# A change to a kernel

A Trainium2 kernel in Tile. Each change is traced through the code before it is run; then its result is given, and at the end why.

## The reference

~~~python
import numpy as np
def setup_inputs():
    batch, c, h, w = (16, 64, 64, 64)
    window_size = 8
    stride = 4
    return {'x': np.random.randn(batch, c, h, w).astype(np.float32), 'window_size': window_size, 'stride': stride}
def reference(x: np.ndarray, window_size: int, stride: int) -> np.ndarray:
    batch, c, h, w = x.shape
    n_h = (h - window_size) // stride + 1
    n_w = (w - window_size) // stride + 1
    result = np.zeros((batch, n_h, n_w, c, window_size, window_size), dtype=np.float32)
    for i in range(n_h):
        for j in range(n_w):
            h_start = i * stride
            w_start = j * stride
            result[:, i, j] = x[:, :, h_start:h_start + window_size, w_start:w_start + window_size].copy()
    return result
import numpy as _np_drawn
_drawn = setup_inputs
def setup_inputs():
    _np_drawn.random.seed(192896458)
    return _drawn()
~~~

## The kernel

This version passes the check below.

~~~python
from contextlib import ExitStack
import concourse.bass as bass
import concourse.tile as tile
from concourse import bass_utils, mybir
from concourse._compat import with_exitstack
@with_exitstack
def kernel_body(
    ctx: ExitStack,
    tc: tile.TileContext,
    x: bass.AP,
    window_size: int,
    stride: int,
    out: bass.AP,
):
    nc = tc.nc
    P = nc.NUM_PARTITIONS
    B, C, H, W = x.shape
    Bo, NH, NW, Co, WSo, WSo2 = out.shape
    WS = int(window_size)
    ST = int(stride)
    assert Bo == B and Co == C and WSo == WS and WSo2 == WS
    f32 = mybir.dt.float32
    i32 = mybir.dt.int32
    ALU = mybir.AluOpType
    CH = 2
    HQ = P // (B * CH)
    CL = C // CH
    RB = H // HQ
    NSLOT = RB // ST
    NWIN = NH * NW
    CFREE = C * WS * WS
    HP = P // CH
    YB = 8
    NY = B // YB
    QP = YB * HQ
    assert HQ == 4 and WS == 2 * ST and QP == 32 and NSLOT == 4
    lpool = ctx.enter_context(tc.tile_pool(name="lpool", bufs=1))
    ipool = ctx.enter_context(tc.tile_pool(name="ipool", bufs=1))
    gpool = ctx.enter_context(tc.tile_pool(name="gpool", bufs=1))
    L = lpool.tile([P, CL, RB, W], f32)
    x_v = x.rearrange("(y b) (ch cl) (hq r) w -> ch y hq b cl (r w)", y=NY, ch=CH, hq=HQ)
    SMALL, HWP = 4, 6
    def load(eng, ch, y, q, c0, c1):
        p0 = ch * HP + y * QP + q
        eng.dma_start(out=L[p0 : p0 + QP - HQ + 1 : HQ, c0:c1, :, :], in_=x_v[ch, y, q, :, c0:c1, :])
    def itile(name):
        return ipool.tile([P, 1], i32, name=name)
    pi, tb, tq, tc_, th, idx, idx_y0, idx_y1, idx_lo, idx_hi = (
        itile(n) for n in ("pi", "tb", "tq", "tc", "th", "idx", "idx_y0", "idx_y1", "idx_lo", "idx_hi")
    )
    FAR = float(2 * B * NWIN)
    nc.gpsimd.iota(pi[:, :], pattern=[[0, 1]], base=0, channel_multiplier=1)
    def bits(d, shift, mask):
        nc.vector.tensor_scalar(out=d[:, :], in0=pi[:, :], scalar1=shift, scalar2=mask, op0=ALU.logical_shift_right, op1=ALU.bitwise_and)
    def mul(d, a, m):
        nc.vector.tensor_scalar(out=d[:, :], in0=a[:, :], scalar1=float(m), scalar2=None, op0=ALU.mult)
    def tt(d, a, b, op):
        nc.vector.tensor_tensor(out=d[:, :], in0=a[:, :], in1=b[:, :], op=op)
    bits(tb, 2, B - 1)
    bits(tq, 0, HQ - 1)
    bits(tc_, 6, 1)
    mul(tb, tb, NWIN)
    mul(th, tq, NSLOT * NW)
    tt(tb, tb, th, ALU.add)
    mul(th, tc_, NW)
    tt(idx, tb, th, ALU.add)
    bits(th, 5, 1)
    mul(idx_y0, th, 1 - YB * NWIN)
    tt(idx_y0, idx_y0, idx, ALU.add)
    nc.vector.tensor_scalar(out=idx_y1[:, :], in0=idx_y0[:, :], scalar1=float(YB * NWIN), scalar2=None, op0=ALU.add)
    nc.vector.tensor_scalar(out=tq[:, :], in0=tq[:, :], scalar1=float(HQ - 1), scalar2=FAR, op0=ALU.is_equal, op1=ALU.mult)
    tt(th, tc_, tq, ALU.mult)
    tt(idx_hi, idx, th, ALU.add)
    nc.vector.tensor_scalar(out=tc_[:, :], in0=tc_[:, :], scalar1=-1.0, scalar2=1.0, op0=ALU.mult, op1=ALU.add)
    tt(th, tc_, tq, ALU.mult)
    tt(idx_lo, tb, th, ALU.add)
    mul(th, tc_, NW)
    tt(idx_lo, idx_lo, th, ALU.add)
    NG = 4
    GF = C * WS * WS
    GG = gpool.tile([P, NG, GF], f32)
    G = [GG[:, n].rearrange("p (c r w) -> p c r w", c=C, r=WS) for n in range(NG)]
    TC = GF // (RB * W)
    FC = NG * TC // CH
    S = [GG[:, ch * NG // CH : (ch + 1) * NG // CH].rearrange("p n f -> p (n f)").rearrange("p (c r w) -> p c r w", c=FC, r=RB) for ch in range(CH)]
    x_b = x.rearrange("b (ch cl) (hq r) w -> ch hq b cl (r w)", ch=CH, hq=HQ)
    for q in range(HQ):
        for ch in range(CH):
            s = S[ch][QP + q : QP + q + (B - 1) * HQ + 1 : HQ]
            (nc.scalar, nc.sync)[ch].dma_start(out=s, in_=x_b[ch, q, :, 0:FC, :])
    for y in range(NY):
        for q in range(HQ):
            hw = y * HQ + q < HWP
            if hw:
                load(nc.sync, 0, y, q, FC + SMALL, CL)
            load(nc.gpsimd, 0, y, q, FC, FC + SMALL if hw else CL)
            load(nc.gpsimd, 1, y, q, FC, CL)
    PC = TC // 2
    first = [(0, ch, c) for ch in range(CH) for c in range(0, FC, PC)]
    then = [(1, ch, c) for ch in range(CH) for c in range(0, FC, PC)]
    for n, (y, ch, c) in enumerate(first + then):
        f = slice(QP + y * QP, QP + (y + 1) * QP)
        d = slice(ch * HP + y * QP, ch * HP + (y + 1) * QP)
        copy = nc.vector.tensor_copy if n % 3 else nc.scalar.copy
        tc.keep_in_program_order(copy(out=L[d, c : c + PC, :, :], in_=S[ch][f, c : c + PC]))
    o_v = out.rearrange("b i j c r w -> (b i j) (c r w)")
    nxt = [min(p + 1, 31) for p in range(32)]
    o_q = out.rearrange("b i j c r w -> i j b (c r w)")
    def free(st):
        tc.declare_no_dep(st.ins, group="stores", reason="each store writes rows of its own")
        tc.add_to_no_dep_group("stores", st.ins)
    def scatter(g, ix, j, s):
        st = nc.gpsimd.indirect_dma_start(
            out=o_v,
            out_offset=bass.IndirectOffsetOnAxis(ap=ix[:, 0:1], axis=0),
            in_=g.rearrange("p c r w -> p (c r w)"),
            in_offset=None,
            element_offset=(s * NW + j) * CFREE,
            bounds_check=B * NWIN - 1,
            oob_is_err=False,
        )
        free(st)
    def fill(g, half, s, j, lo, n, copies):
        d = slice(half * HP + lo, half * HP + lo + n)
        cols = slice(j * ST, j * ST + WS)
        for ch in (half, 1 - half):
            f = slice(ch * HP + lo, ch * HP + lo + n)
            cs = slice(ch * CL, (ch + 1) * CL)
            copy = copies[ch != half]
            if s < NSLOT - 1:
                copy(out=g[d, cs, :, :], in_=L[f, :, s * ST : s * ST + WS, cols])
            else:
                copy(out=g[d, cs, 0:ST, :], in_=L[f, :, s * ST : RB, cols])
                nc.vector.stream_shuffle(out=g[d, cs, ST:WS, :], in_=L[f, :, 0:ST, cols], mask=nxt)
    act, dve = nc.scalar.copy, nc.vector.tensor_copy
    same = list(range(32))
    def shf(out, in_):
        nc.vector.stream_shuffle(out=out, in_=in_, mask=same)
    def split(k, other):
        def both(out, in_):
            act(out=out[:, 0:k], in_=in_[:, 0:k])
            other(out=out[:, k:], in_=in_[:, k:])
        return both
    mix = split(CL // 4, shf)
    EARLY = 3
    ACT_C = 12
    at = 0
    def tile_():
        nonlocal at
        at += 1
        return G[(at - 1) % NG]
    def part(y, j):
        g = tile_()
        order = [(d, ch) for ch in range(CH) for d in range(P // QP)]
        for n, (d, ch) in enumerate(order):
            s, dj = d // NY, d % NY
            cols = slice((j + dj) * ST, (j + dj) * ST + WS)
            f = (ch * NY + y) * QP
            tc.keep_in_program_order(
                (act if n % 3 == 0 else dve)(
                    out=g[d * QP : (d + 1) * QP, ch * CL : (ch + 1) * CL, :, :],
                    in_=L[f : f + QP, :, s * ST : s * ST + WS, cols],
                )
            )
        scatter(g, (idx_y0, idx_y1)[y], j, 0)
    crossed = 0
    def unit(j, s, copies=(shf, mix)):
        nonlocal crossed
        g = tile_()
        if s == 0:
            fill(g, 0, 0, j, 0, HP, (act, copies[0]))
            fill(g, 1, 1, j, 0, HP, (act, copies[1]))
            scatter(g, idx, j, s)
        else:
            turn = 1 - crossed % 2
            crossed += 1
            fill(g, turn, s, j, 0, HP, (act, act))
            fill(g, 1 - turn, s + 1, j, 0, HP, (shf, mix))
            scatter(g, (idx_hi, idx_lo)[turn], j, s)
    for n in range(EARLY):
        part(0, 2 * n)
    plain = [(j, 0) for j in range(2 * EARLY, NW - 1)]
    cross = [(j, 2) for j in range(NW)]
    for n in range(EARLY):
        unit(*plain.pop(0), (dve, dve))
        part(1, 2 * n)
    while plain:
        for w in cross[:3]:
            unit(*w)
        cross = cross[3:]
        unit(*plain.pop(0), *([] if len(plain) else [(split(ACT_C, shf), split(ACT_C, dve))]))
    o_e = out.rearrange("b i j c r w -> j b i (c r w)")
    j = NW - 1
    for s in range(2):
        g = tile_()
        cols = slice(j * ST, j * ST + WS)
        for y in range(NY):
            d = slice(QP + y * QP, QP + (y + 1) * QP)
            for ch in range(CH):
                f = slice(ch * HP + y * QP, ch * HP + (y + 1) * QP)
                for c0, c1, copy in ((0, ACT_C, act), (ACT_C, CL, dve)):
                    copy(out=g[d, ch * CL + c0 : ch * CL + c1, :, :], in_=L[f, c0:c1, s * ST : s * ST + WS, cols])
        g_q = g.rearrange("p c r w -> p (c r w)")
        free(nc.sync.dma_start(out=o_e[j, :, s : s + (HQ - 1) * NSLOT + 1 : NSLOT], in_=g_q[QP : QP + HP]))
_INS = ['x', 'window_size', 'stride']
_OUTS = [((16, 15, 15, 64, 8, 8), 'float32')]
_NUMBERS = {'window_size': 8, 'stride': 4}
def kernel(**inputs):
    import numpy as _np
    import concourse.bacc as _bacc
    import concourse.tile as _tile
    from concourse import mybir as _mybir
    from concourse.bass_utils import run_bass_kernel_spmd as _run
    nc = _bacc.Bacc("TRN2", target_bir_lowering=False, num_devices=1)
    arrays, args = {}, []
    for name in _INS:
        if name in _NUMBERS:
            args.append(_NUMBERS[name])
            continue
        a = _np.ascontiguousarray(inputs[name])
        if a.dtype.kind in "iu":
            a = a.astype(_np.int64)
        arrays[f"in_{name}_dram"] = a
        args.append(nc.dram_tensor(f"in_{name}_dram", a.shape, _mybir.dt.from_np(a.dtype), kind="ExternalInput").ap())
    for i, (shape, dtype) in enumerate(_OUTS):
        dt = _mybir.dt.from_np(_np.dtype(dtype))
        args.append(nc.dram_tensor(f"out_{i}_dram", shape, dt, kind="ExternalOutput").ap())
    with _tile.TileContext(nc) as tc:
        kernel_body(tc, *args)
    r = _run(nc, [arrays], core_ids=[0])
    got = tuple(r.results[0][f"out_{i}_dram"] for i in range(len(_OUTS)))
    return got[0]
~~~

## The check

Each version is built for the chip and then run in the instruction-level simulator with its race detector on. The run must end, and the outputs must be finite and agree with the reference within bounds. A version can fail by a data race, a semaphore race, a deadlock, NaN or inf, wrong values, a read of memory that it has not written, or a refusal by the build. The simulator fills memory that was never written with NaN and refuses most reads of bytes that still belong to an earlier tile. Tile gives a tile its slot at its first write; tiles of one tag take their slots in the order in which the code first writes them, while other ready work may be reordered; a deadlock over slots is found when the kernel is built.

## Change 1, to the kernel above

~~~diff
--- before.py
+++ after.py
@@ -37,45 +37,54 @@
     lpool = ctx.enter_context(tc.tile_pool(name="lpool", bufs=1))
     ipool = ctx.enter_context(tc.tile_pool(name="ipool", bufs=1))
     gpool = ctx.enter_context(tc.tile_pool(name="gpool", bufs=1))
-    L = lpool.tile([P, CL, RB, W], f32)
+    PITCH = RB * W + W // 2
+    Lt = lpool.tile([P, CL, PITCH], f32)
+    L = [Lt[:, :, n * ST : n * ST + RB * W].rearrange("p c (r w) -> p c r w", r=RB) for n in range(2)]
     x_v = x.rearrange("(y b) (ch cl) (hq r) w -> ch y hq b cl (r w)", y=NY, ch=CH, hq=HQ)
+    def lanes(ch, y):
+        p0 = ch * HP + (NY - 1 - y) * QP
+        return slice(p0, p0 + QP)
     SMALL, HWP = 4, 6
     def load(eng, ch, y, q, c0, c1):
-        p0 = ch * HP + y * QP + q
-        eng.dma_start(out=L[p0 : p0 + QP - HQ + 1 : HQ, c0:c1, :, :], in_=x_v[ch, y, q, :, c0:c1, :])
+        p0 = lanes(ch, y).start + q
+        eng.dma_start(out=L[y][p0 : p0 + QP - HQ + 1 : HQ, c0:c1, :, :], in_=x_v[ch, y, q, :, c0:c1, :])
     def itile(name):
         return ipool.tile([P, 1], i32, name=name)
-    pi, tb, tq, tc_, th, idx, idx_y0, idx_y1, idx_lo, idx_hi = (
-        itile(n) for n in ("pi", "tb", "tq", "tc", "th", "idx", "idx_y0", "idx_y1", "idx_lo", "idx_hi")
-    )
     FAR = float(2 * B * NWIN)
+    names = ("pi", "tb", "tq", "th", "tg", "tm", "idx_y0", "idx_y1", "sw", "sw_lo", "sw_hi", "sx", "sx_lo", "sx_hi")
+    pi, tb, tq, th, tg, tm, idx_y0, idx_y1, sw, sw_lo, sw_hi, sx, sx_lo, sx_hi = (itile(n) for n in names)
     nc.gpsimd.iota(pi[:, :], pattern=[[0, 1]], base=0, channel_multiplier=1)
     def bits(d, shift, mask):
         nc.vector.tensor_scalar(out=d[:, :], in0=pi[:, :], scalar1=shift, scalar2=mask, op0=ALU.logical_shift_right, op1=ALU.bitwise_and)
-    def mul(d, a, m):
-        nc.vector.tensor_scalar(out=d[:, :], in0=a[:, :], scalar1=float(m), scalar2=None, op0=ALU.mult)
-    def tt(d, a, b, op):
+    def line(d, a, m, n=0):
+        nc.vector.tensor_scalar(out=d[:, :], in0=a[:, :], scalar1=float(m), scalar2=float(n), op0=ALU.mult, op1=ALU.add)
+    def tt(d, a, b, op=ALU.add):
         nc.vector.tensor_tensor(out=d[:, :], in0=a[:, :], in1=b[:, :], op=op)
-    bits(tb, 2, B - 1)
+    bits(tb, 2, YB - 1)
     bits(tq, 0, HQ - 1)
-    bits(tc_, 6, 1)
-    mul(tb, tb, NWIN)
-    mul(th, tq, NSLOT * NW)
-    tt(tb, tb, th, ALU.add)
-    mul(th, tc_, NW)
-    tt(idx, tb, th, ALU.add)
-    bits(th, 5, 1)
-    mul(idx_y0, th, 1 - YB * NWIN)
-    tt(idx_y0, idx_y0, idx, ALU.add)
-    nc.vector.tensor_scalar(out=idx_y1[:, :], in0=idx_y0[:, :], scalar1=float(YB * NWIN), scalar2=None, op0=ALU.add)
+    bits(th, 6, 1)
+    bits(tg, 5, 1)
+    line(tb, tb, NWIN)
+    line(tm, tq, NSLOT * NW)
+    tt(tb, tb, tm)
+    line(tm, th, NW)
+    tt(tm, tm, tg)
+    tt(idx_y0, tb, tm)
+    line(idx_y1, idx_y0, 1, YB * NWIN)
+    tt(tg, th, tg, ALU.subtract)
+    tt(tg, tg, tg, ALU.mult)
+    line(tm, th, 2 - YB * NWIN, YB * NWIN - 1)
+    tt(sw, tb, tm)
+    line(tg, tg, FAR)
+    tt(sw, sw, tg)
+    line(tm, th, FAR)
+    tt(sw_lo, sw, tm)
+    line(tm, th, -FAR, FAR)
+    tt(sw_hi, sw, tm)
     nc.vector.tensor_scalar(out=tq[:, :], in0=tq[:, :], scalar1=float(HQ - 1), scalar2=FAR, op0=ALU.is_equal, op1=ALU.mult)
-    tt(th, tc_, tq, ALU.mult)
-    tt(idx_hi, idx, th, ALU.add)
-    nc.vector.tensor_scalar(out=tc_[:, :], in0=tc_[:, :], scalar1=-1.0, scalar2=1.0, op0=ALU.mult, op1=ALU.add)
-    tt(th, tc_, tq, ALU.mult)
-    tt(idx_lo, tb, th, ALU.add)
-    mul(th, tc_, NW)
-    tt(idx_lo, idx_lo, th, ALU.add)
+    tt(sx, sw, tq)
+    tt(sx_lo, sw_lo, tq)
+    tt(sx_hi, sw_hi, tq)
     NG = 4
     GF = C * WS * WS
     GG = gpool.tile([P, NG, GF], f32)
@@ -100,12 +109,10 @@
     then = [(1, ch, c) for ch in range(CH) for c in range(0, FC, PC)]
     for n, (y, ch, c) in enumerate(first + then):
         f = slice(QP + y * QP, QP + (y + 1) * QP)
-        d = slice(ch * HP + y * QP, ch * HP + (y + 1) * QP)
         copy = nc.vector.tensor_copy if n % 3 else nc.scalar.copy
-        tc.keep_in_program_order(copy(out=L[d, c : c + PC, :, :], in_=S[ch][f, c : c + PC]))
+        tc.keep_in_program_order(copy(out=L[y][lanes(ch, y), c : c + PC, :, :], in_=S[ch][f, c : c + PC]))
     o_v = out.rearrange("b i j c r w -> (b i j) (c r w)")
     nxt = [min(p + 1, 31) for p in range(32)]
-    o_q = out.rearrange("b i j c r w -> i j b (c r w)")
     def free(st):
         tc.declare_no_dep(st.ins, group="stores", reason="each store writes rows of its own")
         tc.add_to_no_dep_group("stores", st.ins)
@@ -120,30 +127,14 @@
             oob_is_err=False,
         )
         free(st)
-    def fill(g, half, s, j, lo, n, copies):
-        d = slice(half * HP + lo, half * HP + lo + n)
-        cols = slice(j * ST, j * ST + WS)
-        for ch in (half, 1 - half):
-            f = slice(ch * HP + lo, ch * HP + lo + n)
-            cs = slice(ch * CL, (ch + 1) * CL)
-            copy = copies[ch != half]
-            if s < NSLOT - 1:
-                copy(out=g[d, cs, :, :], in_=L[f, :, s * ST : s * ST + WS, cols])
-            else:
-                copy(out=g[d, cs, 0:ST, :], in_=L[f, :, s * ST : RB, cols])
-                nc.vector.stream_shuffle(out=g[d, cs, ST:WS, :], in_=L[f, :, 0:ST, cols], mask=nxt)
     act, dve = nc.scalar.copy, nc.vector.tensor_copy
-    same = list(range(32))
-    def shf(out, in_):
-        nc.vector.stream_shuffle(out=out, in_=in_, mask=same)
-    def split(k, other):
+    def split(k):
         def both(out, in_):
             act(out=out[:, 0:k], in_=in_[:, 0:k])
-            other(out=out[:, k:], in_=in_[:, k:])
+            dve(out=out[:, k:], in_=in_[:, k:])
         return both
-    mix = split(CL // 4, shf)
     EARLY = 3
-    ACT_C = 12
+    ACT_C = CL // 2
     at = 0
     def tile_():
         nonlocal at
@@ -155,53 +146,57 @@
         for n, (d, ch) in enumerate(order):
             s, dj = d // NY, d % NY
             cols = slice((j + dj) * ST, (j + dj) * ST + WS)
-            f = (ch * NY + y) * QP
             tc.keep_in_program_order(
                 (act if n % 3 == 0 else dve)(
                     out=g[d * QP : (d + 1) * QP, ch * CL : (ch + 1) * CL, :, :],
-                    in_=L[f : f + QP, :, s * ST : s * ST + WS, cols],
+                    in_=L[y][lanes(ch, y), :, s * ST : s * ST + WS, cols],
                 )
             )
         scatter(g, (idx_y0, idx_y1)[y], j, 0)
-    crossed = 0
-    def unit(j, s, copies=(shf, mix)):
-        nonlocal crossed
+    o_e = out.rearrange("b i j c r w -> j b i (c r w)")
+    def unit(j, s):
         g = tile_()
-        if s == 0:
-            fill(g, 0, 0, j, 0, HP, (act, copies[0]))
-            fill(g, 1, 1, j, 0, HP, (act, copies[1]))
-            scatter(g, idx, j, s)
+        lo = j > (2 * EARLY if s < 2 else 0)
+        hi = j < NW - 1
+        cross = s == NSLOT - 1
+        cols = slice(j * ST, j * ST + WS)
+        for h in range(CH):
+            a, b = (0 if lo else QP, HP) if h == 0 else (0, HP if hi else QP)
+            d = slice(h * HP + a, h * HP + b)
+            for n, ch in enumerate((h, 1 - h)):
+                f = slice(ch * HP + a, ch * HP + b)
+                cs = slice(ch * CL, (ch + 1) * CL)
+                if cross:
+                    act(out=g[d, cs, 0:ST, :], in_=L[h][f, :, s * ST : RB, cols])
+                    nc.vector.stream_shuffle(out=g[d, cs, ST:WS, :], in_=L[h][f, :, 0:ST, cols], mask=nxt)
+                else:
+                    copy = (act, dve, dve, split(ACT_C))[h * CH + n]
+                    copy(out=g[d, cs, :, :], in_=L[h][f, :, s * ST : s * ST + WS, cols])
+        g_q = g.rearrange("p c r w -> p (c r w)")
+        if cross:
+            for q in range(HQ - 1):
+                free(nc.sync.dma_start(out=o_e[j, :, s + q * NSLOT], in_=g_q[QP + q : QP + HP - HQ + 1 + q : HQ]))
         else:
-            turn = 1 - crossed % 2
-            crossed += 1
-            fill(g, turn, s, j, 0, HP, (act, act))
-            fill(g, 1 - turn, s + 1, j, 0, HP, (shf, mix))
-            scatter(g, (idx_hi, idx_lo)[turn], j, s)
+            free(nc.sync.dma_start(out=o_e[j, :, s : s + (HQ - 1) * NSLOT + 1 : NSLOT], in_=g_q[QP : QP + HP]))
+        outer = ((sw, sx), (sw_lo, sx_lo), (sw_hi, sx_hi))[0 if lo and hi else 1 if lo else 2]
+        scatter(g, outer[cross], j, s)
     for n in range(EARLY):
         part(0, 2 * n)
-    plain = [(j, 0) for j in range(2 * EARLY, NW - 1)]
-    cross = [(j, 2) for j in range(NW)]
+    last = NW - 1
+    js = [2, last, 0, *range(4, last, 2)]
+    below = [(j, NSLOT - 2) for j in js]
+    cross = [(j, NSLOT - 1) for j in js]
+    js = list(range(2 * EARLY + 2, last, 2))
+    plain = [(j, s) for j in js[:-1] for s in range(2)]
+    plain += [(j, s) for s in range(2) for j in (last, 2 * EARLY, js[-1])]
     for n in range(EARLY):
-        unit(*plain.pop(0), (dve, dve))
+        unit(*plain.pop(0))
         part(1, 2 * n)
-    while plain:
-        for w in cross[:3]:
-            unit(*w)
-        cross = cross[3:]
-        unit(*plain.pop(0), *([] if len(plain) else [(split(ACT_C, shf), split(ACT_C, dve))]))
-    o_e = out.rearrange("b i j c r w -> j b i (c r w)")
-    j = NW - 1
-    for s in range(2):
-        g = tile_()
-        cols = slice(j * ST, j * ST + WS)
-        for y in range(NY):
-            d = slice(QP + y * QP, QP + (y + 1) * QP)
-            for ch in range(CH):
-                f = slice(ch * HP + y * QP, ch * HP + (y + 1) * QP)
-                for c0, c1, copy in ((0, ACT_C, act), (ACT_C, CL, dve)):
-                    copy(out=g[d, ch * CL + c0 : ch * CL + c1, :, :], in_=L[f, c0:c1, s * ST : s * ST + WS, cols])
-        g_q = g.rearrange("p c r w -> p (c r w)")
-        free(nc.sync.dma_start(out=o_e[j, :, s : s + (HQ - 1) * NSLOT + 1 : NSLOT], in_=g_q[QP : QP + HP]))
+    while cross:
+        unit(*cross.pop(0))
+        unit(*below.pop(0))
+        if len(plain) > len(cross):
+            unit(*plain.pop(0))
 _INS = ['x', 'window_size', 'stride']
 _OUTS = [((16, 15, 15, 64, 8, 8), 'float32')]
 _NUMBERS = {'window_size': 8, 'stride': 4}
~~~

### Trace

1. Hunks in order. Constants: HP=64, QP=32, CL=32, RB=16, NW=15, NWIN=225, FAR=7200, FC=8, PC=2.
- Hunk 1: `L` becomes two views of `Lt` [128, 32, 1056], at element offsets 0 and 4. `lanes` swaps the quadrants of y, and `load` uses both. Fourteen index tiles in `ipool` get new arithmetic.
- Hunk 2: the staging copies from `S` write `L[y][lanes(ch, y)]`; `o_q` goes.
- Hunk 3: `fill`, `shf` and `mix` go; `split` is ScalarE plus VectorE; `ACT_C`=16.
- Hunk 4: `part` reads the new views. The new `unit` has sync stores plus one scatter. There are new work lists, and the final `j = NW - 1` block goes.
No PSUM and no hand-written semaphore is involved.

2. Space per partition. `Lt` is 32·1056·4 = 135,168 B, `GG` is 65,536 B, together 200,704 B, plus fourteen [128, 1] tiles. The Trainium skill, "SBUF — State Buffer", gives about 208 KiB usable (212,992 B), so about 12 KB is spare. The offset of `L[1]` is 16 B, a multiple of the element size. The channel step of 1056 fits the 16-bit step field.

3. Who writes `Lt`? `lanes(ch, 0)` is 32–63 or 96–127, and `lanes(ch, 1)` is 0–31 or 64–95. y=0 is written through `L[0]` (elements 0–1023) and y=1 through `L[1]` (elements 4–1027). Channels 0:8 come from the staging copies: `S` partition 32+4b+q, `f` = 32–63 for y=0, which is b 0–7. Channels 8:32 come from `load`, with `p0 : p0+29 : 4`, eight partitions for eight batches. So reading y=1 lanes through `L[0]` yields window j−1, and reading y=0 lanes through `L[1]` yields window j+1.

4. `part`. It reads `L[y][lanes(ch, y), ...]`, the view that wrote the data, so there is no shift. Quadrant d holds s=d//2, dj=d%2. `idx_y0` = 225·((p>>2)&7) + 60q + 15·th + tg, where th=p>>6 equals s and tg=(p>>5)&1 equals dj. `tg` is overwritten only after `tt(tm, tm, tg)`. `idx_y1` adds 1800. The six calls cover j 0–5, s 0–1, both y.

5. Layout of `g` in `unit`.
- h=0 reads `L[0]`: g 0–31 is y=1 window j−1, g 32–63 is y=0 window j.
- h=1 reads `L[1]`: g 64–95 is y=1 window j, g 96–127 is y=0 window j+1.
Partitions 32–95 are therefore b 0–15 of window j at 32+4b+q. The plain store `o_e[j, :, s : s+13 : 4]` from `g_q[32:96]` matches that order; for s=2 it gives i=2, 6, 10, 14, inside 15. The cross store uses `g_q[32+q : 93+q : 4]`, 16 partitions, to i=3, 7, 11.

6. Do the shifted reads reach unwritten padding? On y=1 lanes elements 0–3 are unwritten. They would be read through `L[0]` only at j=0, where `lo` is false and `a = QP` drops quadrant 0. The smallest j with `lo` true is 2, columns 8–15. On y=0 lanes elements from 1024 are unwritten. Through `L[1]` with `hi`, j≤12 reaches at most 4+960+55 = 1019. At j=14, `b = HP if hi else QP` leaves only the y=1 lanes. No shifted window runs over a row end either: data columns span 4–59.

7. Scatter indices. `(th − tg)²` is 1 on quadrants 1 and 2, which get FAR, since those rows leave by the sync store. `line(tm, th, 2 - 1800, 1799)` gives 1799 for th=0 (batch +8, window −1) and 1 for th=1 (window +1), as step 5 needs. `sw_lo` adds FAR for th=1 and `sw_hi` adds FAR for th=0; the selector takes `sw_lo` when only `lo` holds and `sw_hi` otherwise. The `sx` family adds FAR where q=3. The largest live row is 1575+180+1799+44 = 3598 ≤ 3599. The largest masked value is under 26,000, exact in fp32. Live indices are distinct within a scatter.

8. Does the scatter read unwritten bytes of `g`? It reads all 128 partitions even when a quadrant is skipped. `G[0..2]` are filled on all partitions by the three `part(0, ·)` calls. `G[3]` is first used by `plain.pop(0)` = (8, 0), where `lo` and `hi` are both true, so both halves are written whole. All four are slices of the single tile `GG`, so a later skipped quadrant holds older data of the same tile, sent to a masked index.

9. Coverage. `js` = [8, 10, 12] gives ten plain units: j in {6, 8, 10, 12, 14} × s in {0, 1}. Unit 6 has `lo` false (6 > 6 fails) and gives window 6 and y=0 of 7. Unit 8 gives y=1 of 7, window 8 and y=0 of 9. This continues to unit 14, which gives y=1 of 13 and window 14. With `part`, every window 0–14 is written once. For s=2 and s=3, `js` = [2, 14, 0, 4, 6, 8, 10, 12] holds all even j, and each odd j gets its halves from its two neighbours.

10. The closing loop. Three plain units are spent early and seven remain. Trip 1: cross 7, 7 > 7 false. Trip 2: cross 6, plain 7→6. Trip 5: cross 3, plain 4→3. Trip 8: cross 0, plain 1→0. All three lists end empty.

11. Cross rows. `act` copies rows 12:16 into `0:ST`. `stream_shuffle` with `nxt` takes rows 0:4 from partition p+1 within a quadrant, which has the same b, the same y and hence the same shift. The q=3 partitions get foreign rows and are dropped by `range(HQ - 1)` and by `sx`. New forms are the 32-partition shuffles: 96–127 → 32–63 at j=0 and 0–31 → 64–95 at j=14. The Trainium skill, "GPSIMD Engine Reference", notes that the shuffle routes between any quadrants at 32 active partitions or fewer. The 64-partition forms start at 0 or 64, with one SBUF input each.

12. Ordering. The removed blocks hold no explicit waits. `free` removes only store-to-store edges, and its stated reason holds, since steps 5, 7 and 9 show each output row written by exactly one store. A sync store and a scatter on one `g` both read it, and the next fill of that `G` slice is a write that Tile orders after its readers. Reads through `L[0]` or `L[1]` overlap the writes on the same tile `Lt`, so those dependencies are tracked by access. Every pool tile is allocated once, so no slot cycle can form.

13. Weighing. No fault was found in space, indices, coverage or order. The riskiest new access is the shifted read into the padded row, closed by `a, b = (0 if lo else QP, HP) if h == 0 else (0, HP if hi else QP)`. Next is the full-tile scatter read of `G[3]`, closed by (8, 0) being the first plain unit. The remaining doubt is the builder's treatment of the 32-partition shuffles. The version is expected to pass.

Verdict before the run: it passes the check (chance of passing: 85 in 100).

### Result

The version passed the check.

## Why change 1 passed

A near version read memory that it had not written, or went out of bounds:

~~~text
RuntimeError: Attempt to read data for sbuf tensor GG_105 (id: 21) accessed memory that's partially uninitialized
~~~

From that version to this one:

~~~diff
--- before.py
+++ after.py
@@ -183,15 +183,18 @@
     for n in range(EARLY):
         part(0, 2 * n)
-    js = list(range(2, NW - 1, 2))
-    plain = [(j, s) for j in (NW - 1, 2 * EARLY, *range(2 * EARLY + 2, NW - 1, 2)) for s in range(2)]
-    below = [(j, NSLOT - 2) for j in (0, NW - 1, *js)]
-    cross = [(j, NSLOT - 1) for j in (NW - 1, 0, *js)]
+    last = NW - 1
+    js = [2, last, 0, *range(4, last, 2)]
+    below = [(j, NSLOT - 2) for j in js]
+    cross = [(j, NSLOT - 1) for j in js]
+    js = list(range(2 * EARLY + 2, last, 2))
+    plain = [(j, s) for j in js[:-1] for s in range(2)]
+    plain += [(j, s) for s in range(2) for j in (last, 2 * EARLY, js[-1])]
     for n in range(EARLY):
         unit(*plain.pop(0))
         part(1, 2 * n)
-    while below:
+    while cross:
         unit(*cross.pop(0))
         unit(*below.pop(0))
-        if plain:
+        if len(plain) > len(cross):
             unit(*plain.pop(0))
 _INS = ['x', 'window_size', 'stride']
~~~

The weakest place is `scatter`, whose `in_=g.rearrange("p c r w -> p (c r w)")` reads all 128 partitions of a `G` slice. `unit` leaves one 32-partition quadrant unwritten when `lo` or `hi` is false. The three `part(0, 2 * n)` calls fill `G[0]` to `G[2]` whole. `G[3]` was written before only as part of `S[1]`, on partitions 32 to 95, so its first user must write both outer quadrants.

`plain = [(j, s) for j in js[:-1] for s in range(2)]` puts (8, 0) first. There `lo` (8 > 6) and `hi` (8 < 14) both hold, so all partitions are written.

In the near version `plain` began with `NW - 1`, so (14, 0) took `G[3]`. With `hi` false, `b` is `QP` for h = 1 and partitions 96 to 127 stayed unwritten. The message names `GG_105` as partially uninitialized but no instruction; the reader is likely that scatter.

The rule comes from the message: such a read of unwritten bytes is refused. By the code, `sw_lo` adds `FAR` to those rows, past `bounds_check`, so the mask did not excuse the read. In the kernel before the change the first `unit` on `G[3]` filled both halves whole. What a chip does with such a read is not run.

The trace in hindsight. The forecast was right. Step 8 decided it: it found that the scatter reads all 128 partitions and that (8, 0) fills `G[3]` whole, the order the near version lacked. Step 11 says "New forms are the 32-partition shuffles: 96–127 → 32–63 at j=0 and 0–31 → 64–95 at j=14". There are four: the `ch == h` pass adds 32–63 → 32–63 at j=0 and 64–95 → 64–95 at j=14. Step 7 says the selector takes `sw_lo` when only `lo` holds "and `sw_hi` otherwise"; where both `lo` and `hi` hold, as at (8, 0), it takes `sw`. Step 12 rested on Tile tracking overlap between the two views of `Lt`, which no printed line shows; the race detector found nothing. The pass settles step 13's doubt about the 32-partition shuffles for the build and the simulator; on a chip they are not run.

To carry over. When a change lets a step fill only part of a rotating buffer whose slots are slices of one single tile, while a scatter reads the whole buffer and masks rows by index, find the first user of each slot in the order of the work list and check that every partition read has been written by then.
